# A change to a kernel

A Trainium2 kernel in raw Bass for eight cores. Each change is traced through the code before it is run; then its result is given, and at the end why.

## The reference

~~~python
import jax, jax.numpy as jnp
from jax import lax
import numpy as np
D_MODEL = 1024
BATCH = 8
SEQ = 4096
DEPTH = 2
N_EVEN = (DEPTH + 1) // 2
N_ODD = DEPTH // 2
EPS = 1e-6
A_WIDTH = D_MODEL // 2
CONV_WIDTH = 3
B_WIDTH = D_MODEL // 2
HG_HEADS = 4
HG_DK = B_WIDTH // HG_HEADS
HG_DV = B_WIDTH // HG_HEADS
HG_CHUNK = 64
IN0_SIZES = (A_WIDTH, A_WIDTH, A_WIDTH, B_WIDTH, B_WIDTH, B_WIDTH, B_WIDTH)
IN0_COLS = sum(IN0_SIZES)
IN0_SPLITS = tuple(int(s) for s in np.cumsum(IN0_SIZES)[:-1])
GM_WIDTH = D_MODEL
GM_GROUPS = 4
GM_CHUNK = 128
D_FF = 4 * D_MODEL
kernel_name = "hybrid_conv_hgrn2_gmlp_adaln"
def rmsnorm(x, g):
    xf = x.astype(jnp.float32)
    inv = lax.rsqrt(jnp.mean(xf * xf, axis=-1, keepdims=True) + EPS)
    return (xf * inv).astype(x.dtype) * g
def layernorm(x, g, b):
    xf = x.astype(jnp.float32)
    mu = jnp.mean(xf, axis=-1, keepdims=True)
    xc = xf - mu
    inv = lax.rsqrt(jnp.mean(xc * xc, axis=-1, keepdims=True) + EPS)
    return (xc * inv).astype(x.dtype) * g + b
def ada_modulation(c, w, b):
    m = jnp.einsum('bd,de->be', jax.nn.silu(c), w) + b
    return jnp.split(m[:, None, :], 6, axis=-1)
def short_conv_mixer(gate_b, gate_c, h, w_conv, b_conv):
    z = gate_c * h
    s = z.shape[1]
    zp = jnp.pad(z, ((0, 0), (CONV_WIDTH - 1, 0), (0, 0)))
    conv = b_conv
    for tap in range(CONV_WIDTH):
        conv = conv + zp[:, tap:tap + s, :] * w_conv[tap]
    return gate_b * conv
def hgrn2_mixer(q, f_logit, i, g, lower_bound, gain):
    f32 = jnp.float32
    bsz, s, _ = q.shape
    n_chunks = s // HG_CHUNK
    lb = lower_bound.astype(f32)
    f = lb + (1.0 - lb) * jax.nn.sigmoid(f_logit.astype(f32))
    log_f = jnp.log(f)
    k = 1.0 - f
    def to_chunks(t, d):
        return t.reshape(bsz, n_chunks, HG_CHUNK, HG_HEADS, d).transpose(1, 0, 3, 2, 4)
    qc = to_chunks(q.astype(f32), HG_DK)
    kc = to_chunks(k, HG_DK)
    lfc = to_chunks(log_f, HG_DK)
    vc = to_chunks(i.astype(f32), HG_DV)
    causal = jnp.tril(jnp.ones((HG_CHUNK, HG_CHUNK), dtype=bool))[:, :, None]
    def step(state, inp):
        qb, kb, lfb, vb = inp
        cum = jnp.cumsum(lfb, axis=2)
        o_inter = jnp.einsum('bhck,bhkv->bhcv', qb * jnp.exp(cum), state)
        diff = cum[:, :, :, None, :] - cum[:, :, None, :, :]
        decay = jnp.exp(jnp.where(causal, diff, -jnp.inf))
        scores = jnp.einsum('bhtk,bhtsk,bhsk->bhts', qb, decay, kb)
        o_intra = jnp.einsum('bhts,bhsv->bhtv', scores, vb)
        last = cum[:, :, -1:, :]
        k_dec = kb * jnp.exp(last - cum)
        new_state = (jnp.exp(last[:, :, 0, :])[..., None] * state
                     + jnp.einsum('bhck,bhcv->bhkv', k_dec, vb))
        return new_state, o_inter + o_intra
    s0 = jnp.zeros((bsz, HG_HEADS, HG_DK, HG_DV), f32)
    _, o = lax.scan(step, s0, (qc, kc, lfc, vc))
    o = o.transpose(1, 0, 3, 2, 4).reshape(bsz, s, HG_HEADS, HG_DV)
    o = o * lax.rsqrt(jnp.mean(o * o, axis=-1, keepdims=True) + EPS)
    o = o.reshape(bsz, s, HG_HEADS * HG_DV) * gain.astype(f32) * jax.nn.silu(g.astype(f32))
    return o.astype(q.dtype)
def spatial_gating_mixer(z, ln_g, ln_b, w_s, b_s):
    u, v = jnp.split(z, 2, axis=-1)
    v = layernorm(v, ln_g, ln_b)
    bsz, s, e = v.shape
    vc = v.reshape(bsz, s // GM_CHUNK, GM_CHUNK, GM_GROUPS, e // GM_GROUPS)
    mask = jnp.tril(jnp.ones((GM_CHUNK, GM_CHUNK), dtype=w_s.dtype))
    w = w_s * mask
    mixed = jnp.einsum('gts,bnsgd->bntgd', w, vc) + b_s.T[None, None, :, :, None]
    return u * mixed.reshape(bsz, s, e)
def setup_inputs(seed: int = 0) -> dict:
    key = jax.random.key(seed)
    ks = jax.random.split(key, 24)
    nrm = jax.random.normal
    D = D_MODEL
    inp = {}
    inp["x"] = nrm(ks[0], (BATCH, SEQ, D), jnp.float32)
    inp["c"] = nrm(ks[1], (BATCH, D), jnp.float32)
    inp["ada_w"] = nrm(ks[2], (DEPTH, D, 6 * D), jnp.float32) * D ** -0.5
    inp["ada_b"] = nrm(ks[3], (DEPTH, 6 * D), jnp.float32) * 0.02
    inp["norm_mix_g"] = 1.0 + 0.02 * nrm(ks[4], (DEPTH, D), jnp.float32)
    inp["norm_ffn_g"] = 1.0 + 0.02 * nrm(ks[5], (DEPTH, D), jnp.float32)
    inp["w_in0"] = nrm(ks[6], (N_EVEN, D, IN0_COLS), jnp.float32) * D ** -0.5
    inp["conv_w"] = nrm(ks[7], (N_EVEN, CONV_WIDTH, A_WIDTH), jnp.float32) * CONV_WIDTH ** -0.5
    inp["conv_b"] = 0.02 * nrm(ks[8], (N_EVEN, A_WIDTH), jnp.float32)
    inp["hg_lb"] = 0.5 * nrm(ks[9], (DEPTH + 1, B_WIDTH), jnp.float32)
    inp["hg_gain"] = 1.0 + 0.02 * nrm(ks[10], (N_EVEN, B_WIDTH), jnp.float32)
    inp["w_out0"] = nrm(ks[11], (N_EVEN, A_WIDTH + B_WIDTH, D), jnp.float32) * (A_WIDTH + B_WIDTH) ** -0.5
    inp["w_in1"] = nrm(ks[12], (N_ODD, D, 2 * GM_WIDTH), jnp.float32) * D ** -0.5
    inp["b_in1"] = 0.02 * nrm(ks[13], (N_ODD, 2 * GM_WIDTH), jnp.float32)
    inp["gm_ln_g"] = 1.0 + 0.02 * nrm(ks[14], (N_ODD, GM_WIDTH), jnp.float32)
    inp["gm_ln_b"] = 0.02 * nrm(ks[15], (N_ODD, GM_WIDTH), jnp.float32)
    inp["gm_ws"] = nrm(ks[16], (N_ODD, GM_GROUPS, GM_CHUNK, GM_CHUNK), jnp.float32) * GM_CHUNK ** -0.5
    inp["gm_bs"] = 1.0 + 0.02 * nrm(ks[17], (N_ODD, GM_GROUPS, GM_CHUNK), jnp.float32)
    inp["w_out1"] = nrm(ks[18], (N_ODD, GM_WIDTH, D), jnp.float32) * GM_WIDTH ** -0.5
    inp["w_ff1"] = nrm(ks[19], (DEPTH, D, D_FF), jnp.float32) * D ** -0.5
    inp["w_ff2"] = nrm(ks[20], (DEPTH, D_FF, D), jnp.float32) * D_FF ** -0.5
    inp["final_g"] = 1.0 + 0.02 * nrm(ks[21], (D,), jnp.float32)
    return inp
def reference(x, c, ada_w, ada_b, norm_mix_g, norm_ffn_g, w_in0, conv_w, conv_b,
              hg_lb, hg_gain, w_out0, w_in1, b_in1, gm_ln_g, gm_ln_b, gm_ws, gm_bs,
              w_out1, w_ff1, w_ff2, final_g):
    lower_bounds = jnp.cumsum(jax.nn.softmax(hg_lb.astype(jnp.float32), axis=0), axis=0)
    for layer in range(DEPTH):
        sh1, sc1, g1, sh2, sc2, g2 = ada_modulation(c, ada_w[layer], ada_b[layer])
        h = rmsnorm(x, norm_mix_g[layer]) * (1.0 + sc1) + sh1
        j = layer // 2
        if layer % 2 == 0:
            p = jnp.einsum('bsd,de->bse', h, w_in0[j])
            a_b, a_c, a_h, b_q, b_f, b_i, b_g = jnp.split(p, IN0_SPLITS, axis=-1)
            y_a = short_conv_mixer(a_b, a_c, a_h, conv_w[j], conv_b[j])
            y_b = hgrn2_mixer(b_q, b_f, b_i, b_g, lower_bounds[layer], hg_gain[j])
            y = jnp.einsum('bse,ed->bsd', jnp.concatenate([y_a, y_b], axis=-1), w_out0[j])
        else:
            z = jax.nn.gelu(jnp.einsum('bsd,de->bse', h, w_in1[j]) + b_in1[j])
            y = spatial_gating_mixer(z, gm_ln_g[j], gm_ln_b[j], gm_ws[j], gm_bs[j])
            y = jnp.einsum('bse,ed->bsd', y, w_out1[j])
        x = x + g1 * y
        h = rmsnorm(x, norm_ffn_g[layer]) * (1.0 + sc2) + sh2
        hid = jnp.square(jax.nn.relu(jnp.einsum('bsd,df->bsf', h, w_ff1[layer])))
        x = x + g2 * jnp.einsum('bsf,fd->bsd', hid, w_ff2[layer])
    return rmsnorm(x, final_g)
~~~

## The kernel

This version passes the check below. Parts that the changes do not touch are left out, as marked.

~~~python
import contextlib
import numpy as np
import concourse.bass as bass
import concourse.mybir as mybir
from concourse.bass_utils import run_bass_kernel_spmd
F32 = mybir.dt.float32
BF16 = mybir.dt.bfloat16
AF = mybir.ActivationFunctionType
ALU = mybir.AluOpType
D = 1024
S = 4096
TT = 512
NT = S // TT
# ... lines 14 to 26 left out
V_LNB = 192
# ... lines 28 to 58 left out
        self.last = None
# ... lines 60 to 64 left out
class Prog:
# ... lines 66 to 77 left out
    def dsem(self):
        n = len(self.dsems)
        if n == len(self.handles):
            self.handles.append(self.stack.enter_context(self.nc.semaphore("d%d" % n)))
        d = DSem(self.handles[n], n)
        self.dsems.append(d)
# ... lines 84 to 101 left out
    def op(self, q, fn, reads=(), writes=(), cost=0.1, dsem=None, table=None, nbytes=0, after=()):
# ... lines 103 to 106 left out
        for b in reads:
            assert b.w is not None or b.lo < 0, b.name
            if b.w is not None:
                preds.add(b.w)
            for x in b.over:
                if x.w is not None:
                    preds.add(x.w)
        for b in writes:
            if b.w is not None:
                preds.add(b.w)
            preds.update(b.r)
            for x in b.over:
                if x.w is not None:
                    preds.add(x.w)
                preds.update(x.r)
        if dsem is not None:
            if dsem.last is not None:
                preds.add(dsem.last)
            dsem.last = o.i
# ... lines 126 to 133 left out
        for b in reads:
            if b.w != o.i:
                b.r.append(o.i)
# ... lines 137 to 142 left out
        o.take = []
        o.holds = set(b.hold for b in list(reads) + list(writes) if b.hold is not None)
        for n in sorted(o.holds):
            if not self.banks[n].users:
                o.take.append(n)
            self.banks[n].users.append(o.i)
        for p in o.preds:
            self.ops[p].succs.append(o.i)
        self.ops.append(o)
# ... lines 152 to 154 left out
    def schedule(self):
# ... lines 156 to 168 left out
        for o in ops:
            if o.npred == 0:
                future[o.q].append((0.0, o.key, o.i))
        left = len(ops)
        while left:
            best = None
            for q in ENGINES:
                if avail[q]:
                    t = free[q]
                elif future[q]:
# ... lines 179 to 209 left out
            if q == "act" and o.table is not None and o.table != table:
                table = o.table
                order[q].append(("table", table))
# ... lines 213 to 222 left out
            for n in o.holds:
                busers[n] -= 1
                b = where[n]
                blast[b].append(o.i)
# ... lines 227 to 229 left out
            order[q].append(("op", o))
            glob.append(o)
            left -= 1
            for s_ in o.succs:
                x = ops[s_]
                x.npred -= 1
                if x.npred == 0:
# ... lines 237 to 242 left out
                    future[x.q].append((r, x.key, x.i))
# ... lines 244 to 246 left out
    def place_waits(self, glob, order):
# ... lines 248 to 252 left out
        for n, o in enumerate(glob):
# ... lines 254 to 256 left out
            for p in sorted(o.preds, key=lambda p: -pos[p]):
# ... lines 258 to 263 left out
                w.append((s, v))
# ... lines 265 to 278 left out
        for q in ENGINES:
            lst = []
            for kind, x in order[q]:
                if kind == "table":
                    lst.append(("t", x))
# ... lines 284 to 287 left out
                for s, v in best.items():
                    lst.append(("w", self.handle(s), v))
                if x.dsem is None:
                    lst.append(("o", x.fn, self.sem[q], 1))
                else:
                    lst.append(("o", x.fn, x.dsem.h, 16))
            self.q[q] = lst
        for q in ENGINES:
            if count[q]:
                self.q["sp"].append(("w", self.sem[q], count[q]))
        for d in self.dsems:
            if d.count:
                self.q["sp"].append(("w", d.h, d.count))
    def handle(self, s):
        return self.sem[s[1]] if s[0] == "q" else self.dsems[s[1]].h
    def emit(self, qn, eng):
        for th in self.q[qn]:
            if th[0] == "w":
                eng.wait_ge(th[1], th[2])
            elif th[0] == "t":
# ... lines 308 to 310 left out
SLOT = 8192
AR = 51680 * 4
KB = 1024
def build_program(ntiles=NT):
# ... lines 315 to 330 left out
    with contextlib.ExitStack() as stack:
        sems = {q: stack.enter_context(nc.semaphore("q_" + q)) for q in ENGINES}
        sb = lambda name, shape, dtype: stack.enter_context(nc.sbuf_tensor("sb_" + name, shape, dtype))
# ... lines 334 to 336 left out
        onesD = sb("onesD", [128, 128], BF16)
# ... lines 338 to 345 left out
        ps = stack.enter_context(nc.psum_tensor("ps", [128, 8, 512], F32))
# ... lines 347 to 350 left out
        def record(P):
# ... lines 352 to 355 left out
            b_consts, b_vcol, b_small, b_sil, b_lb = Buf("consts"), Buf("vcol"), Buf("small"), Buf("sil"), Buf("lb")
            b_mod = [[Buf("mod%d_%d" % (l, g)) for g in range(6)] for l in range(2)]
            b_s1 = [[Buf("s1_%d_%d" % (l, w)) for w in range(2)] for l in range(2)]
            xsb = [[Buf("xs%d_%d" % (t, c)) for c in range(8)] for t in range(NT)]
            def view(off, shape, dtype):
# ... lines 361 to 364 left out
                assert off % 4 == 0 and off + sz <= AR, (off, sz)
                v = arena[0:shape[0], off // 4:(off + sz + 3) // 4]
# ... lines 367 to 371 left out
                elif len(shape) == 4:
                    v = v.rearrange("p (a b c) -> p a b c", b=shape[2], c=shape[3])
                return v, sz
            class Region:
                def __init__(self, start, end=AR):
                    self.o = int(start)
                    self.end = int(end)
                def take(self, name, shape, dtype, nbuf=1):
                    v, sz = view(self.o, shape, dtype)
                    sz = (sz + 31) // 32 * 32
                    per = sz // nbuf
                    bufs = [P.buf("%s%d" % (name, i), self.o + i * per, per) for i in range(nbuf)]
                    self.o += sz
                    assert self.o <= self.end, (name, self.o, self.end)
                    return v, bufs
            def mm(e, out, lhsT, rhs, start, stop, skip=False):
                return e.matmul(out, lhsT, rhs, start=start, stop=stop, skip_group_check=skip)
            def act(out, in_, func, reads, writes, cost=0.6, table=None, bias=None, scale=1.0):
                if bias is None:
                    f = lambda e: e.activation(out=out, in_=in_, func=func, scale=scale)
                else:
                    f = lambda e: e.activation(out=out, in_=in_, func=func, bias=bias, scale=scale)
                return P.op("act", f, reads, writes, cost, table=table)
            def tt(out, in0, in1, op, reads, writes, cost=0.68, q="dve"):
                return P.op(q, lambda e: e.tensor_tensor(out=out, in0=in0, in1=in1, op=op), reads, writes, cost)
            def stt(out, in0, scalar, in1, op0, op1, reads, writes, cost=0.75):
                return P.op("dve", lambda e: e.scalar_tensor_tensor(out=out, in0=in0, scalar=scalar, in1=in1, op0=op0,
                                                                    op1=op1), reads, writes, cost)
# ... lines 400 to 405 left out
            def dma(q, out, in_, reads, writes, ds, nbytes, after=()):
                return P.op(q, lambda e: e.dma_start(out=out, in_=in_), reads, writes, 0.4, dsem=ds, nbytes=nbytes,
                            after=after)
# ... lines 409 to 412 left out
            def group8(bk, lhs, rhs, reads, n=8, start=True, stop=True, cost=1.73):
                pairs = [(lhs(k), rhs(k)) for k in range(n)]
                def f(e):
                    ins = None
                    for k, (a, b) in enumerate(pairs):
                        ins = mm(e, ps[:, bk, :], a, b, start and k == 0, stop and k == n - 1)
                    return ins
                return P.op("pe", f, reads, [bank[bk]], cost)
# ... lines 421 to 425 left out
            def vc(base, i):
                return vcol[:, base + i:base + i + 1]
            wslot = [P.buf("wslot%d" % k, k * SLOT, SLOT) for k in range(16)]
            wds = [P.dsem() for _ in range(16)]
            wlast = []
            def pool_dma(out, in_, reads, writes, ds, nbytes):
                o = dma("pool", out, in_, reads, writes, ds, nbytes, after=[wlast[-4]] if len(wlast) >= 4 else [])
                wlast.append(o)
# ... lines 434 to 444 left out
            RS = Region(196 * 1024)
# ... lines 446 to 448 left out
            P.op("dve", lambda e: e.tensor_copy(out=identb[:], in_=ident), [b_consts], [b_small], 0.2)
            memset(epsc[:], EPS, [b_small])
            memset(onesD[:], 1.0 / D, [b_small])
            memset(ones128[:], 1.0 / 128, [b_small])
            for t in range(2):
                bk = next_main()
                P.op("pe", lambda e, t=t, bk=bk: e.transpose(out=ps[:, bk, 0:128], in_=vrow[:, t, :], identity=ident),
                     [b_vrow, b_consts], [bank[bk]], 0.3)
                P.op("dve", lambda e, t=t, bk=bk: e.tensor_copy(out=vcol[:, t * 128:(t + 1) * 128], in_=ps[:, bk, 0:128]),
                     [bank[bk]], [b_vcol], 0.3)
            act(siluc[:], vcol[:, V_C:V_C + 8], AF.Silu, [b_vcol], [b_sil], 0.25, T_SILU)
            act(etmp[:, 0:12], vcol[:, V_HGLB:V_HGLB + 12], AF.Exp, [b_vcol], [b_lb], 0.25, T_EXP)
            tt(etmp[:, 12:16], etmp[:, 0:4], etmp[:, 4:8], ALU.add, [b_lb], [b_lb], 0.1)
            tt(etmp[:, 12:16], etmp[:, 12:16], etmp[:, 8:12], ALU.add, [b_lb], [b_lb], 0.1)
            P.op("dve", lambda e: e.reciprocal(out=etmp[:, 12:16], in_=etmp[:, 12:16]), [b_lb], [b_lb], 0.1)
            tt(lbc[:, 0:4], etmp[:, 0:4], etmp[:, 12:16], ALU.mult, [b_lb], [b_lb], 0.1)
            ts(lbc[:, 4:8], lbc[:, 0:4], -0.5, 0.5, ALU.mult, ALU.add, [b_lb], [b_lb], 0.1)
            ts(lbc[:, 8:12], lbc[:, 0:4], 0.5, 0.5, ALU.mult, ALU.add, [b_lb], [b_lb], 0.1)
# ... lines 467 to 470 left out
            def ada_piece(l, pc, ap, b, ds):
# ... lines 472 to 474 left out
                def f(e):
                    ins = None
                    for es in range(2):
                        for kc in range(8):
                            ins = mm(e, ps[:, bk, es:es + 1], ap[:, kc, es * 128:(es + 1) * 128], siluc[:, kc:kc + 1],
# ... lines 480 to 484 left out
                tt(modc[:, col:col + 2], ps[:, bk, 0:2], vcol[:, V_ADAB + col:V_ADAB + col + 2], ALU.add,
                   [bank[bk], b_vcol], [b_mod[l][grp]], 0.15)
                if pc % 4 == 3 and grp in (1, 4):
# ... lines 488 to 490 left out
                    stt(s1c[:, o:o + 8], modc[:, l * 48 + grp * 8:l * 48 + grp * 8 + 8], 1.0, vcol[:, base:base + 8],
                        ALU.add, ALU.mult, [b_mod[l][grp], b_vcol], [b_s1[l][w]], 0.15)
            RM = Region(72 * KB, 144 * KB)
# ... lines 494 to 511 left out
            RM = Region(144 * KB, 160 * KB)
# ... lines 513 to 515 left out
            RM = Region(160 * KB, 176 * KB)
            xr, xrb = RM.take("xr", [128, 8, TT], F32, 8)
            RM = Region(176 * KB)
# ... lines 519 to 521 left out
            RM = Region(186.25 * KB)
# ... lines 523 to 533 left out
            xls = [P.dsem() for _ in range(8)]
            xss = [P.dsem() for _ in range(8)]
            nx = {}
            def x_load(ring, src, sbufs, c, t):
# ... lines 538 to 541 left out
                dma("sp", xr[:, s, :], src[c, :, t * TT:(t + 1) * TT], sbufs, [xrb[s]], xls[s], 1 << 18)
                return s
            def norm_a(t, src, sb_of, xr, xrb, sq, sqb, bk=None):
                for c in range(8):
                    s = x_load((xr, xrb, 0), src, sb_of(t, c), c, t)
                    act(sq[:, c, :], xr[:, s, :], AF.Square, [xrb[s]], [sqb[c]])
                if bk is None:
                    bk = next_main()
                group8(bk, lambda k: onesD[:], lambda k: sq[:, k, :], [b_small] + sqb)
                return bk
            def norm_inv(bk, invB, b_inv):
                act(invB, ps[:, bk, :], AF.Ln, [bank[bk], b_small], [b_inv], 0.7, T_EXP, epsc[:, 0:1])
                act(invB, invB, AF.Exp, [b_inv], [b_inv], 0.6, T_EXP, scale=-0.5)
            def norm_b(l, which, t, src, sb_of, xr, xrb, h, hb, invB, b_inv, tmp, tmpb):
                sh = 0 if which == 0 else 3
                for c in range(8):
                    s = x_load((xr, xrb, 0), src, sb_of(t, c), c, t)
                    tb = c % 2
                    tt(tmp[:, tb, :], xr[:, s, :], invB, ALU.mult, [xrb[s], b_inv], [tmpb[tb]])
                    act(h[:, c, :], tmp[:, tb, :], AF.Identity, [tmpb[tb], b_mod[l][sh], b_s1[l][which]], [hb[c]], 0.75,
                        bias=mod(l, sh, c), scale=scol(l, which, c))
            def norm(l, which, t, src, sb_of, xr, xrb, h, hb, invB, b_inv, tmp, tmpb):
                norm_inv(norm_a(t, src, sb_of, xr, xrb, h, hb), invB, b_inv)
                norm_b(l, which, t, src, sb_of, xr, xrb, h, hb, invB, b_inv, tmp, tmpb)
            def m0_norm(t):
                p = t % 2
                norm(0, 0, t, x_d, lambda t, c: [], xr, xrb, hTs[p], hTbs[p],
                     invB, b_inv, tmp, tmpb)
            WV, WF, WQ, WG, WC, WH, WB, WO0, WO1 = range(9)
            win = {k: slot_view(k, "k") for k in range(9)}
            def m0_proj(t, slot, j, after=()):
# ... lines 573 to 575 left out
                group8(bk, lambda k: w[:, k, j * 128:(j + 1) * 128], lambda k: hTs[p][:, k, :],
                       [wslot[slot]] + hTbs[p] + list(after))
                return bk
            def m0_v(t, g):
                p = t % 2
                bk = next_main()
                w = win[WV]
                group8(bk, lambda k: hTs[p][:, k, g * 128:(g + 1) * 128], lambda k: w[:, k, :],
                       [wslot[WV]] + hTbs[p])
                act(vts[p][:, g, :], ps[:, bk, :], AF.Copy, [bank[bk]], [vtbs[p][g]])
            def m0_f(t, j):
                s = (j % 2) * 5
                bk = m0_proj(t, WF, j)
                act(G[:, s, :], ps[:, bk, :], AF.Tanh, [bank[bk]], [Gb[s]], table=T_SILU, scale=0.5)
            def m0_g(t, j):
                bk = m0_proj(t, WG, j)
                act(sg[:, j, :], ps[:, bk, :], AF.Silu, [bank[bk]], [sgb[j]], table=T_SILU)
            def c8(ap, t=64):
                return ap.rearrange("p (c t) -> p c t", t=t)
            def m0_gates(t, j):
# ... lines 596 to 604 left out
                ts(a2, a0, -1.0, 1.0, ALU.mult, ALU.add, [b0], [b2])
                P.op("dve", lambda e: e.tensor_tensor_scan(out=a3, data0=cmask, data1=a1, initial=0.0, op0=ALU.mult,
                                                           op1=ALU.add), [b1, b_consts], [b3], 1.22)
# ... lines 608 to 611 left out
                tt(v16(a0), v16(a3), v16(a3)[:, :, 31:32].to_broadcast([128, 16, 32]), ALU.subtract, [b3], [b0])
                act(a0, a0, AF.Exp, [b0], [b0], table=T_EXP, scale=-1.0)
                v4 = lambda ap: ap.rearrange("p (c h t) -> p h c t", h=2, t=32)
                tt(el[:, u, :], c8(a4)[:, :, 31], c8(a4)[:, :, 63], ALU.mult, [b4], [elb[u]], 0.1)
                tt(KO(0), v4(a2), v4(a1), ALU.mult, [b2, b1], [Kb[u]])
                tt(KO(512), v4(a2), v4(a0), ALU.mult, [b2, b0], [Kb[u]])
                tt(KS0, KD0, c8(a4)[:, :, 63:64].to_broadcast([128, 8, 32]), ALU.mult,
                   [Kb[u], b4], [Kb[u]], 0.4)
                bk = m0_proj(t, WQ, j, [b3])
                stt(Q[:, 2 * u, :], ps[:, bk, :], la(j), a4, ALU.mult, ALU.mult, [bank[bk], b4, b_lb], [Qb[2 * u]])
                tt(c8(Q[:, 2 * u + 1, :])[:, :, 0:32], c8(Q[:, 2 * u, :])[:, :, 32:64],
                   c8(a4)[:, :, 31:32].to_broadcast([128, 8, 32]), ALU.mult, [Qb[2 * u], b4], [Qb[2 * u + 1]], 0.4)
            def m0_unit(t, j):
# ... lines 625 to 629 left out
                psT = ps[:, BT, :].bitcast(BF16)
# ... lines 631 to 636 left out
                P.op("pe", fT, [Kb[u], b_small], [bank[BT]], 0.4)
                act(kdT[:, u, :], psT[:, 0:512], AF.Copy, [bank[BT]], [kdTb[u]])
                BSC = next_main()
                def fS(e):
                    ins = None
                    for g in range(4):
                        for I in range(2):
                            lhs = Kf[:, u * 1568 + I * 512 + g * 128:u * 1568 + I * 512 + g * 128 + 128]
                            rhs = Q4[:, 0, 2 * g:2 * g + 2, I * 32:I * 32 + 32]
                            out = ps[:, BSC, g * 128:(g + 1) * 128].rearrange("p (c t) -> p c t", t=64)[:, :, I * 32:I * 32 + 32]
                            ins = mm(e, out, lhs, rhs, True, True)
                    return ins
                P.op("pe", fS, [Kb[u], Qb[2 * u]], [bank[BSC]], 0.8)
                tt(scT[:, u, :].rearrange("p (g t) -> p g t", t=128), ps[:, BSC, :].rearrange("p (g t) -> p g t", t=128),
                   maskbd.unsqueeze(1).to_broadcast([128, 4, 128]), ALU.mult, [bank[BSC], b_consts], [scTb[u]])
                BU = [next_main(), next_main()]
                def fU(e):
                    ins = None
                    for half in range(2):
                        r0 = half * 64
                        for g in range(4):
                            ins = mm(e, ps[:, BU[half], g * 128:(g + 1) * 128], kdT[r0:r0 + 64, u, g * 128:(g + 1) * 128],
# ... lines 659 to 662 left out
                def fI(e):
                    ins = None
                    for g in range(4):
                        ins = mm(e, ps[:, BO, g * 128:(g + 1) * 128], vts[p][:, g, j * 128:(j + 1) * 128],
# ... lines 667 to 670 left out
                for c in range(8):
# ... lines 672 to 674 left out
                    stt(dst, src, el[:, u, c:c + 1], ps[:, bk, (c // 2) * 128:(c // 2) * 128 + 128], ALU.mult, ALU.add,
# ... lines 676 to 682 left out
                for part in range(2):
                    def fX(e, part=part):
                        ins = None
                        for c in range(part * 4, part * 4 + 4):
                            ins = mm(e, ps[:, BO, c * 64:(c + 1) * 64].rearrange("p (a t) -> p a t", t=32),
# ... lines 688 to 690 left out
                act(osq, ps[:, BO, :], AF.Square, [bank[BO]], [osqb])
                BZ = next_main()
                P.op("pe", lambda e: mm(e, ps[:, BZ, :], ones128[:], osq, True, True), [osqb, b_small], [bank[BZ]], 0.25)
                act(invo, ps[:, BZ, :], AF.Ln, [bank[BZ], b_small], [invob], 0.7, T_EXP, epsc[:, 0:1])
                act(invo, invo, AF.Exp, [invob], [invob], 0.6, T_EXP, scale=-0.5)
                stt(t1, ps[:, BO, :], vc(V_GAIN, j), sg[:, j, :], ALU.mult, ALU.mult, [bank[BO], osqb, sgb[j], b_vcol], [t1b])
                tt(ycB[:, j, :], t1, invo, ALU.mult, [t1b, invob], [ycBb[j]])
            def m0_conv(t, j):
                p = t % 2
                r = j % 2
                bk = m0_proj(t, WC, j)
                act(acv[:, r, :], ps[:, bk, :], AF.Copy, [bank[bk]], [acvb[r]])
                bk = m0_proj(t, WH, j, [acvb[r]])
                act(zz[:, r, 0:2], hal[:, j, 0:2], AF.Copy, [halb[j]], [zzb[r]], 0.22)
                tt(zz[:, r, 2:TT + 2], ps[:, bk, :], acv[:, r, :], ALU.mult, [bank[bk], acvb[r]], [zzb[r]])
                act(acc[:, r, :], zz[:, r, 2:TT + 2], AF.Identity, [zzb[r], b_vcol], [accb[r]], 0.75, bias=vc(V_CONVB, j),
                    scale=vc(V_CONVW, 8 + j))
                act(hal[:, j, 0:2], zz[:, r, TT:TT + 2], AF.Copy, [zzb[r]], [halb[j]], 0.22)
                for tap in (1, 0):
                    stt(acc[:, r, :], zz[:, r, tap:tap + TT], vc(V_CONVW, tap * 4 + j), acc[:, r, :], ALU.mult, ALU.add,
                        [zzb[r], accb[r], b_vcol], [accb[r]])
                bk = m0_proj(t, WB, j, [zzb[r]])
                tt(ycAs[p][:, j, :], ps[:, bk, :], acc[:, r, :], ALU.mult, [bank[bk], accb[r]], [ycAbs[p][j]])
            def m0_out(t):
                p = t % 2
                for c in range(8):
                    s = x_load((xr, xrb, 4), x_d, [], c, t)
                    bk = next_main()
                    w = win[WO0 + c // 4]
                    group8(bk, lambda k: w[:, k, (c % 4) * 128:(c % 4) * 128 + 128],
                           lambda k: ycAs[p][:, k, :] if k < 4 else ycB[:, k - 4, :],
                           [wslot[WO0 + c // 4]] + ycAbs[p] + ycBb)
                    stt(xr[:, s, :], ps[:, bk, :], mod(0, 2, c), xr[:, s, :], ALU.mult, ALU.add,
# ... lines 724 to 726 left out
                v, _ = view(n * 4096, [128, 8, 256], BF16)
                b = P.buf("ada0_%d" % n, n * 4096, 4096)
                ada_piece(0, n, v, b, P.dsem())
            xst = []
            for t in range(2):
                xv, xvb = Region(G0 if t == 0 else 7 * SLOT).take("x0_%d" % t, [128, 8, TT], F32, 8)
# ... lines 733 to 739 stand in the diff
            memset(Sc[:], 0.0, Scb)
            memset(Kf, 0.0, Kb)
            for t in range(2):
                xv, xvb = xst[t]
                h, hb = hTs[t], hTbs[t]
                for c in range(8):
                    act(h[:, c, :], xv[:, c, :], AF.Square, [xvb[c]], [hb[c]])
                bk = next_main()
                group8(bk, lambda k: onesD[:], lambda k: h[:, k, :], [b_small] + hb)
                norm_inv(bk, invB, b_inv)
                for c in range(8):
                    tt(xv[:, c, :], xv[:, c, :], invB, ALU.mult, [xvb[c], b_inv], [xvb[c]])
# ... lines 752 to 763 stand in the diff
                load_w(WO0 + k, "k", wo0v[:, :, k * 512:(k + 1) * 512])
            def m0_pair(t, j):
                for i in (j, j + 1):
                    m0_f(t, i)
                for i in (j, j + 1):
                    m0_g(t, i)
            def m0_step_ada(t, k):
# ... lines 771 to 776 stand in the diff
                v1 = wff1_d[l].rearrange("(kc p) e -> p kc e", p=128)
                v2 = wff2_d[l].rearrange("(fc p) d -> p fc d", p=128)
                ho, xo = (144, 128) if final else (128, 144)
                hid, hidb = Region(ho * KB).take("hid%d" % l, [128, 16, TT], BF16, 16)
                xa0, xab0 = Region(xo * KB).take("fx0%d" % l, [128, 8, TT], F32, 8)
                R = Region(160 * KB)
# ... lines 783 to 795 stand in the diff
                    ads = [P.dsem(), P.dsem()]
                lsem = [[P.dsem() for _ in range(4)] for _ in range(2)]
                ssem = [[P.dsem() for _ in range(4)] for _ in range(2)]
                def load(t):
                    xa, xab = xas[t % 2], xabs[t % 2]
                    for q in range(4):
                        dma("sp", xa[:, 2 * q:2 * q + 2, :],
                            xs_d[2 * q:2 * q + 2, :, t * TT:(t + 1) * TT].rearrange("c p t -> p c t"),
                            xsb[t][2 * q:2 * q + 2], xab[2 * q:2 * q + 2], lsem[t % 2][q], 1 << 19)
# ... lines 805 to 813 stand in the diff
                        tb = c % len(tmb)
                        tt(tm[:, tb, :], xa[:, c, :], inv, ALU.mult, [xab[c], invb_], [tmb[tb]])
                        act(h[:, c, :], tm[:, tb, :], AF.Identity, [tmb[tb], b_mod[l][3], b_s1[l][1]], [hb[c]], 0.75,
                            bias=mod(l, 3, c), scale=scol(l, 1, c))
                def ff1(t, half):
                    for fl in range(16):
# ... lines 820 to 822 left out
                        group8(bk, lambda k: w[:, k, (fc % 4) * 128:(fc % 4) * 128 + 128], lambda k: h[:, k, :],
                               [wslot[m1s[fc // 4]]] + hb)
                        r = fl % 2
                        act(rt[:, r, :], ps[:, bk, :], AF.Relu, [bank[bk]], [rtb[r]])
                        tt(hid[:, fl, :], rt[:, r, :], rt[:, r, :], ALU.mult, [rtb[r]], [hidb[fl]], 0.43)
                def ff2(t, half):
                    xa, xab = xas[t % 2], xabs[t % 2]
                    for c in range(8):
                        bk = next_main()
                        for part in range(2):
                            def lhs(k, part=part):
                                fl = part * 8 + k
                                return w2[half * 4 + fl // 4][:, fl % 4, c * 128:(c + 1) * 128]
                            group8(bk, lhs, lambda k, part=part: hid[:, part * 8 + k, :],
                                   [wslot[m2s[half * 4 + part * 2 + i]] for i in range(2)] + hidb[part * 8:part * 8 + 8],
                                   start=part == 0, stop=part == 1)
# ... lines 839 to 845 stand in the diff
                        dma("sp", dst[2 * q:2 * q + 2, :, t * TT:(t + 1) * TT].rearrange("c p t -> p c t"),
                            xa[:, 2 * q:2 * q + 2, :], xab[2 * q:2 * q + 2], bufs[2 * q:2 * q + 2],
                            ssem[t % 2][q], 1 << 19)
# ... lines 849 to 855 stand in the diff
                        stt(xa[:, c, :], xa[:, c, :], vc(V_FING, c), fiv, ALU.mult, ALU.mult,
                            [xab[c], fivb, b_vcol], [xab[c]])
                    store(t, out_d, [Buf("o") for _ in range(8)])
                def pre():
                    P.key_shift = -300
                    load(0)
                    norm_f(0)
                    P.key_shift = 0
                def run(hook):
# ... lines 865 to 869 left out
                    for t in range(NT):
# ... lines 871 to 873 left out
                        if t + 1 < NT:
# ... lines 875 to 878 left out
                        if t + 1 < NT:
                            norm_f(t + 1)
                        if t == NT - 1 and hook is not None:
                            hook()
                        ff2(t, 1)
                        if final:
                            final_norm(t)
                        else:
                            store(t, xs_d, xsb[t])
                return pre, run
            def m1():
# ... lines 890 to 899 stand in the diff
                uT, ub = R.take("u", [128, 8, TT], BF16, 8)
                ym, ymb = R.take("ym", [128, 8, TT], BF16, 8)
                R = Region(128 * KB)
                gv, gvb = R.take("gv", [128, 8, 512], F32, 8)
                xr, xrb = R.take("m1x", [128, 8, TT], F32, 8)
                h1, hb1 = R.take("m1h1", [128, 8, TT], BF16, 8)
                t1, t1b = R.take("m1t", [128, 2, TT], F32, 2)
                R = Region(176 * KB)
                h0, hb0 = R.take("m1h0", [128, 8, TT], BF16, 8)
                hs, hbs = [h0, h1], [hb0, hb1]
                wmT, (wmb,) = R.take("wmT", [128, 4, 128], BF16)
                onb, (onbb,) = R.take("onb", [128, 128], BF16)
                st6, st6b = R.take("st6", [128, 4, 16], F32, 4)
                mv, (mvb,) = R.take("mv", [128, 4, 2], F32)
                rs, (rsb,) = R.take("rs", [128, 4], F32)
                nb, (nbb,) = R.take("nb", [128, 4], F32)
                R = Region(186.25 * KB)
                invB, (b_inv,) = R.take("m1inv", [128, TT], F32)
                tmp, tmpb = R.take("m1tmp", [128, 2, TT], F32, 2)
                bvB, (bvb,) = R.take("bvB", [128, D], F32)
                gp, gpb = R.take("gp", [128, 2, 512], F32, 2)
                xb = lambda t, c: [xsb[t][c]]
                nbk = {}
                def n1a(t):
                    nbk[t] = norm_a(t, xs_d, xb, xr, xrb, sq, sqb)
                def n1i(t):
# ... lines 926 to 931 stand in the diff
                    bk = next_main()
                    w = wi[2 + hh]
                    group8(bk, lambda k: h[:, k, g * 128:(g + 1) * 128], lambda k: w[:, k, :], [wslot[hh]] + hb)
                    tt(gp[:, hh, :], ps[:, bk, :], bvB[:, hh * 512:(hh + 1) * 512], ALU.add, [bank[bk], bvb], [gpb[hh]])
                    act(gv[:, k, :], gp[:, hh, :], AF.Gelu_apprx_tanh, [gpb[hh]], [gvb[k]], table=T_GELU)
                    P.op("dve", lambda e: e.bn_stats(out=st6[:, g, hh * 6:hh * 6 + 6], in_=gv[:, k, :]),
# ... lines 938 to 940 left out
                def v_rs():
                    act(rs, mv[:, :, 1], AF.Ln, [mvb, b_small], [rsb], 0.25, T_EXP, epsc[:, 0:1])
                    act(rs, rs, AF.Exp, [rsb], [rsb], 0.25, T_EXP, scale=-0.5)
                    stt(nb, mv[:, :, 0], -1.0, rs, ALU.mult, ALU.mult, [mvb, rsb], [nbb], 0.1)
                def v_ln():
                    for g in range(4):
# ... lines 947 to 950 left out
                        else:
                            ts(vn[:, g, :], gg, rs[:, g:g + 1], nb[:, g:g + 1], ALU.mult, ALU.add, rd, [vnb[g]], 0.8)
                def u_mm(t, ec):
                    h, hb = hs[t % 2], hbs[t % 2]
                    bk = next_main()
                    w = wi[ec // 4]
                    group8(bk, lambda k: w[:, k, (ec % 4) * 128:(ec % 4) * 128 + 128], lambda k: h[:, k, :],
                           [wslot[2 + ec // 4]] + hb)
                    act(uT[:, ec, :], ps[:, bk, :], AF.Gelu_apprx_tanh, [bank[bk], b_vcol], [ub[ec]], 0.69, T_GELU,
                        vc(V_BIN1U, ec))
                def c_mm(ec):
                    bk = next_main()
                    def f(e):
                        ins = None
                        for g in range(4):
                            ins = mm(e, ps[:, bk, g * 128:(g + 1) * 128], vn[:, g, ec * 128:(ec + 1) * 128],
                                     wmT[:, ec // 2, :], True, True)
                        return ins
                    P.op("pe", f, vnb + [wmb], [bank[bk]], 0.4)
                    r = ec % 2
                    stt(t1[:, r, :].rearrange("p (g t) -> p g t", t=128),
                        ps[:, bk, :].rearrange("p (g t) -> p g t", t=128), vc(V_LNG, ec),
                        RB[:, ec, :].unsqueeze(1).to_broadcast([128, 4, 128]), ALU.mult, ALU.add,
                        [bank[bk], b_vcol, RBb[ec]], [t1b[r]])
                    tt(ym[:, ec, :], t1[:, r, :], uT[:, ec, :], ALU.mult, [t1b[r], ub[ec]], [ymb[ec]])
                def o_part(t):
                    for c in range(8):
# ... lines 978 to 980 left out
                        group8(bk, lambda k: w[:, k, (c % 4) * 128:(c % 4) * 128 + 128], lambda k: ym[:, k, :],
                               [wslot[4 + c // 4]] + ymb)
                        stt(xr[:, s, :], ps[:, bk, :], mod(l, 2, c), xr[:, s, :], ALU.mult, ALU.add,
                            [bank[bk], xrb[s], b_mod[l][2]], [xrb[s]])
                        dma("sp", xs_d[c, :, t * TT:(t + 1) * TT], xr[:, s, :], [xrb[s]], [xsb[t][c]], xss[s], 1 << 18)
                def pre():
# ... lines 987 to 989 left out
                    dma("sp", bsB, rows_d[0:1, R_BS:R_BS + 512].partition_broadcast(128), [], [bsb], d2, 1 << 18)
                    dma("sp", ws, gmws_d.rearrange("g t s -> t g s"), [], [wsb], d3, 1 << 18)
                    tt(ws, ws, tril.unsqueeze(1).to_broadcast([128, 4, 128]), ALU.mult, [wsb, b_consts], [wsb])
                    memset(onb, 1.0, [onbb])
                    bk0 = next_main()
                    def f(e):
                        ins = None
                        for g in range(4):
                            ins = e.transpose(out=ps[:, bk0, g * 128:(g + 1) * 128], in_=ws[:, g, :], identity=ident)
                        return ins
                    P.op("pe", f, [wsb, b_consts], [bank[bk0]], 0.8)
                    act(wmT, ps[:, bk0, :].rearrange("p (g t) -> p g t", t=128), AF.Copy, [bank[bk0]], [wmb])
# ... lines 1002 to 1016 stand in the diff
                        load_w(4 + i, "k", wo1v[:, :, i * 512:(i + 1) * 512])
                    for k in range(8):
                        v_mm(0, k)
                    n1a(1)
                    v_rs()
                    n1i(1)
                    v_ln()
                    n1b(1)
                    for t in range(NT):
                        for k in range(8):
                            u_mm(t, k)
                            c_mm(k)
                            if t + 1 < NT:
                                v_mm(t + 1, k)
                            if k == 2 and t + 2 < NT:
                                n1a(t + 2)
                        if t + 1 < NT:
                            v_rs()
                            if t + 2 < NT:
                                n1i(t + 2)
                            v_ln()
                        if t + 2 < NT:
                            n1b(t + 2)
                        if t == NT - 1:
# ... lines 1041 to 1085 stand in the diff
            f0_run(m1_pre)
            m1_run()
            f1[1](None)
        handles, assign = [], None
        for _ in range(2):
            P = Prog(nc, stack, sems, handles, assign)
            record(P)
# ... lines 1093 to 1123 left out
def make_vecs(b, c, ada_b, norm_mix_g, norm_ffn_g, conv_w, conv_b, hg_lb, hg_gain, b_in1, final_g, gm_ln_g, gm_ln_b):
# ... lines 1125 to 1137 left out
    v[V_LNB:V_LNB + 8] = gm_ln_b[0].reshape(8, 128)
    return v
def make_in_maps(x, c, ada_w, ada_b, norm_mix_g, norm_ffn_g, w_in0, conv_w, conv_b, hg_lb, hg_gain, w_out0,
# ... lines 1141 to 1151 left out
    for b in range(NCORES):
# ... lines 1153 to 1156 left out
        maps.append(m)
# ... lines 1158 to 1166 left out
~~~

## The check

Each version is built for the chip and then run in the instruction-level simulator with its race detector on. The run must end, and the outputs must be finite and agree with the reference within bounds. A version can fail by a data race, a semaphore race, a deadlock, NaN or inf, wrong values, a read of memory that it has not written, or a refusal by the build. The simulator fills memory that was never written with NaN and refuses most reads of bytes that still belong to an earlier tile. The race detector takes semaphore waits and drains, with what follows from them, as order. Queue order serves between TensorE's matmuls and transposes, except in the row-tile case below; on another engine it does not order a compute instruction's write after an earlier compute instruction's read, whatever the distance. It also counts as data races, when nothing orders them, two engines on one PSUM bank and 32-partition quadrant, reads included; two matmuls from different row tiles of one tiling mode into one bank and quadrant; and two Pool instructions in which different Q7 cores both read or both write the same 16 partitions, the cores being counted from each operand's start partition. A wait on an engine's compute instruction covers its earlier compute instructions. Most reads of SBUF or PSUM bytes last written under another tensor's name are refused, padding included.

## Change 1, to the kernel above

~~~diff
--- before.py
+++ after.py
@@ -733,7 +733,7 @@
                 xst.append((xv, xvb))
                 for q in range(4):
                     dma("sp", xv[:, 2 * q:2 * q + 2, :], x_d[2 * q:2 * q + 2, :, t * TT:(t + 1) * TT].rearrange("c p t -> p c t"),
-                        [], xvb[2 * q:2 * q + 2], xls[t * 4 + q], 1 << 19)
+                        [], xvb[2 * q:2 * q + 2], xls[t * 4 + q], 1 << 19, after=wlast[-1:] if t else ())
             for k, ch in ((WV, 5), (WC, 1), (WH, 2), (WB, 0), (WF, 4), (WG, 6), (WQ, 3)):
                 load_w(k, "k", w0v[:, :, ch * 512:(ch + 1) * 512])
             memset(hal[:], 0.0, halb)
@@ -752,12 +752,10 @@
                     act(h[:, c, :], xv[:, c, :], AF.Identity, [xvb[c], b_mod[0][0], b_s1[0][0]], [hb[c]], 0.75,
                         bias=mod(0, 0, c), scale=scol(0, 0, c))
             m0_ada = [8, 9, 10, 11] + list(range(12, 24))
-            for t in range(2):
-                for g in range(4):
-                    m0_v(t, g)
-            for t in range(2):
-                for j in range(4):
-                    m0_conv(t, j)
+            for g in range(4):
+                m0_v(0, g)
+            for j in range(4):
+                m0_conv(0, j)
             for n in m0_ada[:4]:
                 ada_piece(0, n, ad1, ad1b, ad1s)
             for k in range(2):
@@ -771,6 +769,18 @@
                 if t < 6:
                     for n in m0_ada[4 + 2 * t + k:5 + 2 * t + k]:
                         ada_piece(0, n, ad1, ad1b, ad1s)
+            def sq_bufs(off, name):
+                a, ab = Region(off).take(name, [128, 3, TT], F32, 3)
+                b, bb = Region(off + 6144).take(name + "b", [128, TT], BF16)
+                return [a[:, 0, :], a[:, 1, :], a[:, 2, :], b], ab + bb
+            def sum_sq(x, xb, c, q, qb):
+                if c == 0:
+                    act(q[2], x, AF.Square, [xb], [qb[2]])
+                    return
+                i = c % 2
+                act(q[i], x, AF.Square, [xb], [qb[i]])
+                o = 3 if c == 7 else 2
+                tt(q[o], q[i], q[2], ALU.add, [qb[i], qb[2]], [qb[o]])
             def ffn(l, final, m1s, m2s):
                 w1 = [slot_view(k, "k") for k in m1s]
                 w2 = [slot_view(k, "w") for k in m2s]
@@ -783,13 +793,14 @@
                 xa1, xab1 = R.take("fx1%d" % l, [128, 8, TT], F32, 8)
                 xas, xabs = [xa0, xa1], [xab0, xab1]
                 h, hb = R.take("fh%d" % l, [128, 8, TT], BF16, 8)
+                hq, hqb = sq_bufs(176 * KB, "fhq%d" % l)
                 rt, rtb = R.take("frt%d" % l, [128, 2, TT], BF16, 2)
                 R = Region(186.25 * KB)
                 inv, (invb_,) = R.take("finv%d" % l, [128, TT], F32)
                 if final:
                     tm, tmb = R.take("ftm%d" % l, [128, 1, TT], F32, 1)
                     fiv, (fivb,) = R.take("ffiv%d" % l, [128, TT], F32)
-                    fsq, fsqb = R.take("fsq%d" % l, [128, 8, TT], BF16, 8)
+                    fq, fqb = sq_bufs(R.o, "fsq%d" % l)
                 else:
                     tm, tmb = R.take("ftm%d" % l, [128, 2, TT], F32, 2)
                     adr = [R.take("fad%d_%d" % (l, i), [128, 8, 256], BF16) for i in range(2)]
@@ -805,9 +816,9 @@
                 def norm_f(t):
                     xa, xab = xas[t % 2], xabs[t % 2]
                     for c in range(8):
-                        act(h[:, c, :], xa[:, c, :], AF.Square, [xab[c]], [hb[c]])
+                        sum_sq(xa[:, c, :], xab[c], c, hq, hqb)
                     bk = next_main()
-                    group8(bk, lambda k: onesD[:], lambda k: h[:, k, :], [b_small] + hb)
+                    P.op("pe", lambda e: mm(e, ps[:, bk, :], onesD[:], hq[3], True, True), [b_small, hqb[3]], [bank[bk]], 0.25)
                     act(inv, ps[:, bk, :], AF.Ln, [bank[bk], b_small], [invb_], 0.7, T_EXP, epsc[:, 0:1])
                     act(inv, inv, AF.Exp, [invb_], [invb_], 0.6, T_EXP, scale=-0.5)
                     for c in range(8):
@@ -839,7 +850,7 @@
                         stt(xa[:, c, :], ps[:, bk, :], mod(l, 5, c), xa[:, c, :], ALU.mult, ALU.add,
                             [bank[bk], xab[c], b_mod[l][5]], [xab[c]])
                         if final and half == 1:
-                            act(fsq[:, c, :], xa[:, c, :], AF.Square, [xab[c]], [fsqb[c]])
+                            sum_sq(xa[:, c, :], xab[c], c, fq, fqb)
                 def store(t, dst, bufs):
                     xa, xab = xas[t % 2], xabs[t % 2]
                     for q in range(4):
@@ -849,7 +860,7 @@
                 def final_norm(t):
                     xa, xab = xas[t % 2], xabs[t % 2]
                     bk = next_main()
-                    group8(bk, lambda k: onesD[:], lambda k: fsq[:, k, :], [b_small] + fsqb)
+                    P.op("pe", lambda e: mm(e, ps[:, bk, :], onesD[:], fq[3], True, True), [b_small, fqb[3]], [bank[bk]], 0.25)
                     act(fiv, ps[:, bk, :], AF.Ln, [bank[bk], b_small], [fivb], 0.7, T_EXP, epsc[:, 0:1])
                     act(fiv, fiv, AF.Exp, [fivb], [fivb], 0.6, T_EXP, scale=-0.5)
                     for c in range(8):
@@ -890,10 +901,10 @@
                 l = 1
                 wi = [slot_view((k + 2) % 4, "k") for k in range(4)]
                 wo = [slot_view(4 + k, "k") for k in range(2)]
-                R = Region(80 * KB, 88 * KB)
-                RB, RBb = R.take("RB", [128, 8, 128], F32, 8)
+                R = Region(88 * KB, 96 * KB)
                 bsB, (bsb,) = R.take("bsB", [128, 512], F32)
                 ws, (wsb,) = R.take("ws", [128, 4, 128], F32)
+                RB, RBb = Region(120 * KB).take("RB", [128, 8, 128], F32, 8)
                 R = Region(88 * KB, 128 * KB)
                 sq, sqb = R.take("m1sq", [128, 8, TT], BF16, 8)
                 vn, vnb = R.take("vn", [128, 4, D], BF16, 4)
@@ -926,6 +937,7 @@
                     norm_inv(nbk[t], invB, b_inv)
                 def n1b(t):
                     norm_b(1, 0, t, xs_d, xb, xr, xrb, hs[t % 2], hbs[t % 2], invB, b_inv, tmp, tmpb)
+                rbk = []
                 def v_mm(t, k):
                     h, hb = hs[t % 2], hbs[t % 2]
                     g, hh = k // 2, k % 2
@@ -1002,15 +1014,17 @@
                     bk1 = next_main()
                     P.op("pe", lambda e: mm(e, ps[:, bk1, :], onb, wmT.rearrange("p g t -> p (g t)"), True, True),
                          [onbb, wmb], [bank[bk1]], 0.25)
-                    for ec in range(8):
-                        g = ec // 2
-                        stt(RB[:, ec, :], ps[:, bk1, g * 128:(g + 1) * 128], vc(V_LNB, ec), bsB[:, g * 128:(g + 1) * 128],
-                            ALU.mult, ALU.add, [bank[bk1], b_vcol, bsb], [RBb[ec]], 0.35)
+                    rbk.append(bk1)
                     n1a(0)
                     n1i(0)
                     n1b(0)
                     P.key_shift = 0
                 def run():
+                    bk1 = rbk[0]
+                    for ec in range(8):
+                        g = ec // 2
+                        stt(RB[:, ec, :], ps[:, bk1, g * 128:(g + 1) * 128], vc(V_LNB, ec), bsB[:, g * 128:(g + 1) * 128],
+                            ALU.mult, ALU.add, [bank[bk1], b_vcol, bsb], [RBb[ec]], 0.35)
                     for i in (2, 3, 0, 1):
                         load_w((i + 2) % 4, "k", w1v[:, :, i * 512:(i + 1) * 512])
                     for i in range(2):
@@ -1041,45 +1055,41 @@
                             f1[0]()
                         o_part(t)
                 return pre, run
-            f1 = ffn(1, True, [6, 7, 8, 9, 2, 3, 11, 12], [0, 1, 10, 13, 4, 5, 14, 15])
+            f1 = ffn(1, True, [6, 7, 8, 9, 3, 11, 12, 13], [10, 0, 1, 2, 14, 4, 5, 15])
             m0_pair(0, 0)
             m0_gates(0, 0)
+            conv_next = [4]
+            def m0_conv_upto(n):
+                while conv_next[0] < min(n, 4 * NT):
+                    m0_conv(conv_next[0] // 4, conv_next[0] % 4)
+                    conv_next[0] += 1
+            AHEAD = 3
             for t in range(NT):
                 last = t == NT - 1
+                if 2 <= t + 1 < NT:
+                    m0_norm(t + 1)
                 m0_gates(t, 1)
                 m0_unit(t, 0)
-                if t >= 2:
-                    m0_conv(t, 0)
-                if 2 <= t + 1 < NT:
-                    m0_norm(t + 1)
+                m0_conv_upto(4 * t + 1 + AHEAD)
                 m0_pair(t, 2)
                 m0_gates(t, 2)
-                if last:
-                    m0_conv(t, 1)
                 m0_unit(t, 1)
-                if last:
-                    m0_conv(t, 2)
-                elif t >= 2:
-                    m0_conv(t, 1)
+                m0_conv_upto(4 * t + 2 + AHEAD)
                 m0_step_ada(t, 0)
                 m0_gates(t, 3)
-                if last:
-                    m0_conv(t, 3)
                 m0_unit(t, 2)
-                if t >= 2 and not last:
-                    m0_conv(t, 2)
+                m0_conv_upto(4 * t + 3 + AHEAD)
                 if t + 1 < NT:
                     m0_pair(t + 1, 0)
                     m0_gates(t + 1, 0)
                 m0_unit(t, 3)
-                if t >= 2 and not last:
-                    m0_conv(t, 3)
+                m0_conv_upto(4 * t + 4 + AHEAD)
                 m0_step_ada(t, 1)
-                if 2 <= t + 1 < NT:
+                if t + 1 < NT:
                     for g in range(4):
                         m0_v(t + 1, g)
                 if last:
-                    f0_pre, f0_run = ffn(0, False, [WV, WF, WG, WQ, WO0, WO1, 10, 11], [WC, WH, WB, 9, 12, 13, 14, 15])
+                    f0_pre, f0_run = ffn(0, False, [WC, WH, WB, WV, WO0, WO1, 10, 11], [WF, WG, WQ, 9, 12, 13, 14, 15])
                     f0_pre()
                 m0_out(t)
             m1_pre, m1_run = m1()
~~~

### Trace

1. Hunks, in order.
 - Start-up loads: the `x_d` loads for t=1 gain `after=wlast[-1:]`.
 - Preamble: `m0_v` and `m0_conv` run for tile 0 only.
 - New `sq_bufs` and `sum_sq`: three F32 rows plus one BF16 row, 7168 bytes.
 - `ffn`: `hq` at 176 KB, over `h`. `fq` replaces `fsq` when `final`.
 - `norm_f`, `ff2`, `final_norm`: squares are summed by tensor_tensor, followed by one matmul instead of eight.
 - `m1`: `bsB` and `ws` move to 88 KB, `RB` to 120 KB.
 - `m1.pre` and `m1.run`: the eight `RB` operations move from `pre` to the head of `run`, with the bank kept in `rbk`.
 - Main loop: convolutions run ahead by `AHEAD = 3`, `m0_norm` comes first, and the `ffn` slot lists change.

2. Start-up loads. `pool_dma` passes `after=[wlast[-4]]`, and its results are what `wlast` holds, so `wlast[-1:]` has the same element kind. An empty list gives an empty slice. The edge goes to an earlier operation only, so it closes no cycle.

3. Convolutions ahead. `conv_next` starts at 4.
 - t=0: the limits are 4, 5, 6, 7, giving conv(1,0), (1,1), (1,2).
 - t=1: the limits are 8 to 11, giving (1,3), (2,0), (2,1), (2,2).
 - t=7: the first limit is min(32,32), giving (7,3), and the later ones give nothing.

 Does any convolution read `hTs` before it is made? conv(2,0) is recorded in iteration 1, after `m0_norm(2)` at its top. conv(1,·) reads the preamble's tile 1. Does `m0_norm(t+1)` overwrite something still needed? It replaces tile t-1, whose convolutions, gates and V products were all recorded by the end of iteration t-1. `ycAs[(t+1)%2]` is next written after `m0_out(t-1)` has been recorded. `hal[:, j]` keeps its order because `conv_next` is monotone. `m0_v(t+1)` runs at the end of iteration t, for t+1 = 1 to 7, and tile 0 comes from the preamble. These places close.

4. `sum_sq`. c=0 writes `q[2]`. For c=1, `q[1]` gets the square and `q[2]` becomes the sum. c=2 uses `q[0]`. c=7 writes `q[1]`, and the addition goes to `q[3]` in BF16. All eight terms are present. The single matmul with `onesD` = 1/1024 sums over the partitions and covers 512 columns, one bank. Only the per-partition sum is rounded, so the averaged error is small. The F32 inputs are in SBUF at the same start partition.

5. Placement of `hq`. `h` is 8 KB at 176 KB, while `hq` covers 176 KB to 183 KB, so they alias. In `norm_f` the matmul reads `hq[3]` before the loop that writes `h[:, c, :]`, and `op` adds `x.w` and `x.r` of every overlapping buffer for writes. The next `norm_f(t+1)` comes just before `ff2(t, 1)`, which does not read `h`. The bookkeeping of `b.over` is left out, but the arena already relies on it. The alias is harmless in recorded order.

6. Placement of `fq`. `R.o` = 186.25 KB + three rows of 2 KB = 192.25 KB = 196864 bytes. Adding 7168 gives 204032, and `AR` = 206720. It fits, and is smaller than the old 8 KB `fsq`.

7. `m1` layout in bytes from the KB marks. `bsB` is 512 F32 = 2 KB at 88–90 KB. `ws` is 2 KB at 90–92 KB. Then `R = Region(88 * KB, 128 * KB)` starts again at 88:
 - `sq`, 8×512 BF16, at 88–96, with 1 KB per chunk
 - `vn` at 96–104
 - `uT` at 104–112
 - `ym` at 112–120

 `RB` is 4 KB at 120–124, clear of these. Before the change `bsB` was at 84–86 KB, apart from `sq`. Now `sq[0]` and `sq[1]` lie exactly on `bsB`, and `sq[2]`, `sq[3]` on `ws`.

8. Is every value in that shared range dead before `sq` is written? `ws`: `pre` loads it, masks it, transposes it and copies it to `wmT`. All its readers are recorded before `n1a(0)`, so the overlap with `ws` closes. `bsB` is written in `pre` by `dma("sp", bsB, rows_d[0:1, R_BS:R_BS + 512]...)`. Its only printed readers are the `RB` operations, `stt(RB[:, ec, :], ps[:, bk1, ...], vc(V_LNB, ec), bsB[:, g * 128:(g + 1) * 128], ...)`, and these now stand in `run`.

 `pre` ends with `n1a(0)`, `n1i(0)`, `n1b(0)`. `n1a(0)` calls `norm_a(0, xs_d, xb, xr, xrb, sq, sqb)`, which does `act(sq[:, c, :], xr[:, s, :], AF.Square, ...)` for c = 0 to 7. So c=0 and c=1 overwrite all of `bsB`. The hook calls `m1_pre` inside `f0_run`, and `m1_run()` follows `f0_run(m1_pre)`. Nothing printed reloads `bsB`.

9. Could the scheduler still place the reads earlier? When the `RB` operation is recorded with `bsb` in its reads, `for x in b.over: if x.w is not None: preds.add(x.w)` makes it wait for the Square writes of `sqb[0]` and `sqb[1]`. Those writes in turn come after the `bsB` DMA through the same `over` rule. The reads therefore follow the overwrite on every schedule. This is no race: the wrong contents are read in a fully ordered way. The only visible assertion on reads, `b.w is not None`, holds for `bsb`, since the overlapping write does not clear it.

10. What does `RB` receive? Each F32 word of `bsB` now holds two BF16 squares of tile 0's residual. The upper half is an ordinary finite BF16, so the word reads as a finite number near x² of one token. It stands where `gm_bs`, about 1 ± 0.02, belongs. It varies by partition, although `bsB` should be equal on all of them. For ec=0 and 1, words 0–127 cover tokens 0–255 of chunk 0. For ec=6 and 7, words 384–511 lie in chunk 1. All eight `RB` blocks are affected.

 `c_mm` adds `RB` to the mixed value and multiplies by `uT`, in every tile. The term replaced is the main part of the gate, so `y` of layer 1 departs greatly everywhere. The bytes were written, and both views are slices of the one `arena`, so no never-written or other-tensor read is met.

11. Bank of `bk1`. It is held from `pre` to `run`, as `nbk` already is across `n1a(t + 2)` and `n1i(t + 2)`. The `RB` writes at 120–124 KB lie in slot 15, the last of layer 0's `m2s`, so they must follow `ff2(7, 1)`. In `run` they are recorded after it. The bank allocator is left out; one longer hold by itself shows no cycle.

12. Slot lists. `f0` gets [4,5,6,0,7,8,10,11] and [1,3,2,9,12,13,14,15]. `f1` gets [6,7,8,9,3,11,12,13] and [10,0,1,2,14,4,5,15]. Each pair names the sixteen slots once. The load lines are left out, and buffer edges cover reuse in recorded order.

13. Weighing. One fault is certain on every schedule: `bsB` at 88 KB is overwritten by `sq` in `n1a(0)` before `run` reads it. It is ordered and finite, so neither a race nor NaN comes first. The forecast is an ended run whose output differs strongly from the reference.

Verdict before the run: it gives wrong values (chance of passing: 3 in 100).

### Result

The version gave wrong values.

~~~text
output 0 (8, 4096, 1024): relative error 9.903e-01 (under 2e-2 is asked for); farthest at (3, 3259, 684): -12.814404487609863 for 1.206462025642395
~~~

## Trying a fix

Steps 7 to 10 found this fault: `bsB` at 88 KB is overwritten by `sq` in `n1a(0)` before `run` reads it. The relative error 9.903e-01 of output 0, and -12.814404487609863 against 1.206462025642395 at (3, 3259, 684), fit a spoiled `RB`. The repair tried here keeps `bsB` intact until `run`.

~~~diff
--- before.py
+++ after.py
@@ -902,5 +902,5 @@
                 wi = [slot_view((k + 2) % 4, "k") for k in range(4)]
                 wo = [slot_view(4 + k, "k") for k in range(2)]
-                R = Region(88 * KB, 96 * KB)
+                R = Region(80 * KB, 88 * KB)
                 bsB, (bsb,) = R.take("bsB", [128, 512], F32)
                 ws, (wsb,) = R.take("ws", [128, 4, 128], F32)
~~~

`bsB` and `ws` take 80 to 84 KB, in slot 10, clear of `sq` and every other printed `m1` buffer. In layer 0 slot 10 serves `ff1` only, whose last use precedes the hook. Layer 1 reuses it as `m2s[0]`; its left-out load is likely recorded after `m1_run`, as slot 0 needed before, so it waits for the `RB` reads. `RB` stays at 120 KB. The remaining risk is a second fault in left-out lines. Chance of passing: 92 in 100.

The patched version passed the check.

The pass confirms that moving `bsB` out of `sq`'s bytes cures the fault (the patched version was not run on a chip). The patch gives up slot 10 until the `RB` operations at the head of `run`. "In layer 0 slot 10 serves `ff1` only" holds for the ffn lists alone: the mixer's `Region(72 * KB, 144 * KB)` spans those bytes too. The order of the `ff1` calls and weight loads rested on left-out lines; no hunk was tested alone.

## Why change 1 failed

The rule comes from `op`: its `over` loops order overlapping buffers as they are recorded, and do not preserve contents that a later operation still needs. Before the change `bsB` lay at 84–86 KB, apart from `sq`, and its readers in `pre` came before `n1a(0)`. A chip would be harmed too, because the dependencies themselves force the overwrite first; it was not run there.

The trace in hindsight. The verdict before the run was right, and by the right cause. Steps 7 and 8 decided it, and step 9 ruled out a race on these bytes. The recounts hold: 204032 for the end of `fq`, convolution limits 4 to 7 and 8 to 11, and sixteen distinct slots in each pair of lists. Steps 5, 11 and 12 leaned on left-out lines, namely the building of `b.over`, the bank allocator and the weight loads. The patched version keeps all three places and passes, which settles those doubts for this check only. Step 9 leaned on the building of `b.over` too; the result, wrong values and no reported race, agrees with it. No run showed a second fault.

To carry over. When reads of a staged buffer move later, or the buffer gets a new arena offset, list every write to the same bytes recorded between its fill and its last read; alias tracking orders those writes but does not save the contents.
